# A change to a kernel

A Trainium2 kernel in raw Bass. Each change is traced through the code before it is run; then its result is given, and at the end why.

## The inputs

From the reference program:

~~~python
D_MODEL = 2048
BATCH = 1
SEQ = 256
DEPTH = 1
GRID_W = 64
CTX_LEN = 256
D_MIX = D_MODEL
HEAD_DIM = 128
D_ATTN = D_MIX // 2
N_Q_HEADS = D_ATTN // HEAD_DIM
N_KV_HEADS = 2
Q_PER_KV = N_Q_HEADS // N_KV_HEADS
D_KV = N_KV_HEADS * HEAD_DIM
WINDOW = 128
BLOCK = 128
D_GMLP = D_MIX // 4
N_GMLP_HEADS = D_GMLP // HEAD_DIM
GMLP_CHUNK = 128
D_CONV = D_MIX - D_ATTN - D_GMLP
CONV_WIDTH = 31
Q_END = D_ATTN
K_END = Q_END + D_KV
V_END = K_END + D_KV
G_END = V_END + 2 * D_GMLP
D_IN = G_END + 2 * D_CONV
N_EXPERTS = 16
N_EXPERT_GROUPS = 4
EXPERTS_PER_GROUP = N_EXPERTS // N_EXPERT_GROUPS
TOP_K = 2
D_EXPERT = 1024
ROPE_THETA = 10000.0
EPS = 1e-6
NEG_INF = -1e30
kernel_name = 'hybrid_parallel_heads_dit_block'
_drawn_inputs = setup_inputs
def setup_inputs(seed: int = 0) -> dict:
    key = jax.random.key(seed)
    ks = jax.random.split(key, 26)
    f32 = jnp.float32
    D = D_MODEL
    def nrm(k, shape, s):
        return jax.random.normal(k, shape, f32) * s
    return {
        'x': nrm(ks[0], (BATCH, SEQ, D), 1.0),
        'c': nrm(ks[1], (BATCH, D), 1.0),
        'ctx': nrm(ks[2], (BATCH, CTX_LEN, D), 1.0),
        'c_ctx': nrm(ks[3], (D,), 1.0),
        'w_mod': nrm(ks[4], (DEPTH, D, 6 * D), 0.5 * D ** -0.5),
        'b_mod': nrm(ks[5], (DEPTH, 6 * D), 0.02),
        'norm_mix_g': 1.0 + nrm(ks[6], (DEPTH, D), 0.02),
        'norm_ffn_g': 1.0 + nrm(ks[7], (DEPTH, D), 0.02),
        'w_in': nrm(ks[8], (DEPTH, D, D_IN), D ** -0.5),
        'w_out': nrm(ks[9], (DEPTH, D_MIX, D), D_MIX ** -0.5),
        'q_norm_g': 1.0 + nrm(ks[10], (DEPTH, HEAD_DIM), 0.02),
        'k_norm_g': 1.0 + nrm(ks[11], (DEPTH, HEAD_DIM), 0.02),
        'attn_sink': nrm(ks[12], (DEPTH, N_Q_HEADS), 0.5),
        'gmlp_ln_g': 1.0 + nrm(ks[13], (DEPTH, D_GMLP), 0.02),
        'gmlp_ln_b': nrm(ks[14], (DEPTH, D_GMLP), 0.02),
        'gmlp_w_s': nrm(ks[15], (DEPTH, N_GMLP_HEADS, GMLP_CHUNK, GMLP_CHUNK), GMLP_CHUNK ** -0.5),
        'gmlp_b_s': 1.0 + nrm(ks[16], (DEPTH, N_GMLP_HEADS, GMLP_CHUNK), 0.02),
        'conv_w': nrm(ks[17], (DEPTH, CONV_WIDTH, D_CONV), CONV_WIDTH ** -0.5),
        'conv_b': nrm(ks[18], (DEPTH, D_CONV), 0.02),
        'conv_ln_g': 1.0 + nrm(ks[19], (DEPTH, D_CONV), 0.02),
        'conv_ln_b': nrm(ks[20], (DEPTH, D_CONV), 0.02),
        'w_router': nrm(ks[21], (D, N_EXPERTS), D ** -0.5),
        'router_bias': nrm(ks[22], (N_EXPERTS,), 0.01),
        'w_gate': nrm(ks[23], (DEPTH, N_EXPERTS, D, D_EXPERT), D ** -0.5),
        'w_up': nrm(ks[24], (DEPTH, N_EXPERTS, D, D_EXPERT), D ** -0.5),
        'w_down': nrm(ks[25], (DEPTH, N_EXPERTS, D_EXPERT, D), D_EXPERT ** -0.5),
    }
def setup_inputs(seed=0):
    import zlib
    import numpy as np
    out = dict(_drawn_inputs(seed))
    spreads = {}
    factors = {'norm_mix_g': 5.218,
     'q_norm_g': 24.207,
     'k_norm_g': 25.789,
     'attn_sink': 8.0,
     'gmlp_ln_g': 33.024,
     'gmlp_ln_b': 34.322,
     'gmlp_b_s': 32.171,
     'conv_b': 64.0,
     'conv_ln_g': 200.0,
     'conv_ln_b': 64.0,
     'norm_ffn_g': 8.0,
     'router_bias': 7.804}
    for name, (base, spread) in spreads.items():
        noise = np.random.default_rng([zlib.crc32(name.encode()), seed]).standard_normal(out[name].shape)
        drawn = base * np.exp(spread * noise) if base else spread * noise
        out[name] = __import__('jax').numpy.asarray(drawn.astype(out[name].dtype))
    for name, factor in factors.items():
        out[name] = (out[name] * factor).astype(out[name].dtype)
    return out
~~~

## The kernel

This version passes the check below. Parts that the changes do not touch are left out, as marked.

~~~python
from contextlib import ExitStack
import numpy as np
import concourse.bass as bass
from concourse import mybir
F32 = mybir.dt.float32
I32 = mybir.dt.int32
ALU = mybir.AluOpType
ACT = mybir.ActivationFunctionType
AX = mybir.AxisListType
P = 128
D = 2048
KT = D // P
SEQ = 256
TT = SEQ // P
# ... lines 15 to 24 left out
SLOTS = 8
PRE_SLOTS = 6
HALF = D // 2
HALF_SLOTS = 4
CH = 2048
BASE, REST = 32, 64
BLK = BASE + REST
NBLK = -(-SEQ // BLK)
CAND = NBLK * NE
JOBS = NE + (2 * SEQ - NE) // BLK + 1
NUMBERS = 3 * JOBS
JCH = 24
OUT_PIECES = [(0, 0, 1024), (0, 1024, 2048), (1, 0, 1024), (1, 1024, 1536), (1, 1536, 2048)]
JPAIR = JCH // 2
FIRST_EXPERT = NE - 1
# ... lines 40 to 53 stand in the diff
    halves = {2: 0, 5: 1}
    hpos = 0
    for g in range(KV_, 7):
        for c in range(4):
            busy = (g, c) >= (Q1_, 3) and hpos < NH
            seq += [("win", g, 4 * c + i) for i in range(3)]
            if busy:
                seq.append(("head", hpos, 1))
            seq.append(("win", g, 4 * c + 3))
            if g == KV_:
                seq += [("gate", 3 * c + i) for i in range(3)]
            elif g == Q1_ and c < 2:
                seq += [("gate", 12 + 2 * c + i) for i in range(2)]
            seq += after.get((g, c), [])
            if busy:
                seq.append(("head", hpos, 2))
                hpos += 1
            if (g, c) >= (Q1_, 2) and hpos < NH:
# ... lines 72 to 85 stand in the diff
            ("route", 1)]
    for k in range(KT):
        seq.append(("first", k))
        if k in (7, 11):
            seq.append(("route", 2 if k == 7 else 3))
        if k == 9:
            seq.append(("kind",))
    return seq
SCHEDULE = make_schedule()
CHUNK_STEPS = [s for s in SCHEDULE if s[0] in ("mod", "wout", "gate") or (s[0] == "win" and s[2] % 4 == 0)]
NPRE = len(CHUNK_STEPS)
NUMBER = {s: n for n, s in enumerate(CHUNK_STEPS)}
def constants():
# ... lines 99 to 112 left out
    t = {
        "ident": p == c,
# ... lines 115 to 148 left out
CONST_AT, ALL_COLS, _ = constants()
CONST_COLS = CONST_AT["cos"][0]
def build(nc, x, ctx, params, consts, b_half, b_gate, w_mix, w_half, w_gmod, w_in, w_out, w_gate, w_up, w_down, out):
    with ExitStack() as stack:
        def sb(name, shape, dt=F32):
            return stack.enter_context(nc.sbuf_tensor(name, shape, dt))
        def sem(name):
            return stack.enter_context(nc.semaphore(name))
        ring = sb("ring", [P, SLOTS, CH])
        const = sb("const", [P, CONST_COLS])
        late = sb("late", [P, CH + PARAMS])
        rope_heads, param = late[:, 0:CH], late[:, CH:]
        big = sb("big", [P, 2 * TT * D + KT * 2 * SEQ + P])
        tokens = big[:, 0:2 * TT * D].rearrange("p (t d) -> p t d", t=2 * TT)
        nT_all = big[:, 2 * TT * D:]
        early = sb("early", [P, 2, D])
# ... lines 165 to 169 left out
        modcol = sb("modcol", [P, 5, KT, 2])
# ... lines 171 to 175 left out
        ss = sb("ss", [P, 8])
# ... lines 177 to 186 left out
        rope = rope_heads[:, 0:1024].rearrange("p (i t d) -> p i t d", i=4, t=TT)
        heads = rope_heads[:, 1024:2048]
        def k_(name):
            at, n = CONST_AT[name]
            if at >= CONST_COLS:
                return heads[:, at - CONST_COLS:at - CONST_COLS + n]
            return const[:, at:at + n]
# ... lines 194 to 196 left out
        ident, ones = k_("ident"), k_("ones")
# ... lines 198 to 203 left out
        mixT = tokens[:, TT:2 * TT, :].rearrange("p a d -> p (a d)").rearrange("p (k t) -> p k t", k=KT)
        nT = nT_all[:, 0:KT * 2 * SEQ].rearrange("p (k t) -> p k t", k=KT)
        hrT = nT_all[:, TT * D:2 * TT * D].rearrange("p (k t) -> p k t", k=KT)
# ... lines 207 to 211 left out
        xg_second = part(big, TT * D, KT * BLK).rearrange("p (k s) -> p k s", k=KT)
# ... lines 213 to 230 left out
        MORE = 2 * TT * D + TT * D + P
        job_pairs = [ring[:, i:i + 2, :].rearrange("p s n -> p (s n)") for i in (6, 0, 2, 4)]
        job_pairs += [big[:, MORE:MORE + 2 * CH], late[:, 0:2 * CH]]
        job_pairs += [nT_all[:, 0:2 * CH], big[:, TT * D:2 * TT * D], once[:]]
        total = nT_all[:, 0:TT * D].rearrange("p (t d) -> p t d", t=TT)
# ... lines 236 to 239 left out
        vbuf = bufA[:].rearrange("p (t n) -> p t n", t=TT)
        ubuf = bufB[:].rearrange("p (t n) -> p t n", t=TT)
        mix_g, ffn_g = par("gains")[:, 0:16], par("gains")[:, 16:32]
        b_s, cv_g, cv_b = par("b_s"), par("cv_g"), par("cv_b")
        b_mix = par("b_mix").rearrange("p (s k) -> p s k", s=2)
        half_slots = ring[:, PRE_SLOTS:SLOTS, :].rearrange("p s (h n) -> p (s h) n", h=2)
        ps = stack.enter_context(nc.psum_tensor("ps", [P, 8, N], F32))
        Z = [ps[:, i, :] for i in range(4)]
        S = [ps[:, 4, :], ps[:, 5, :]]
        C = [ps[:, 2, :], ps[:, 3, :]]
        T, M = ps[:, 6, :], ps[:, 7, :]
        Gb, Ub, Db = [ps[:, 1, 0:256], ps[:, 0, :]], [ps[:, 3, 0:256], ps[:, 2, :]], [ps[:, 0, :], ps[:, 2:4, :]]
# ... lines 252 to 259 stand in the diff
        shift_done = sem("shift_done")
        gate_bias_in, gate_saved = sem("gate_bias_in"), sem("gate_saved")
        first_ready, first_saved = sem("first_ready"), sem("first_saved")
        half_scaled = sem("half_scaled")
        half_free = sem("half_free")
        landed = [sem(f"landed{i}") for i in range(SLOTS)]
        job_landed = [sem(f"job_landed{i}") for i in range(len(job_pairs))]
        slot_free = sem("slot_free")
        zeroed = sem("zeroed")
        silu_done = sem("silu_done")
        sumsq_done, scaled, tokT_done = sem("sumsq_done"), sem("scaled"), sem("tokT_done")
        tokT_act, tokT_dve = sem("tokT_act"), sem("tokT_dve")
        row_done, row_saved, ext_done, modcol_saved = (sem(s) for s in (
            "row_done", "row_saved", "ext_done", "modcol_saved"))
        scale_done, nT_ready, nC_ready = sem("scale_done"), sem("nT_ready"), sem("nC_ready")
        a_saved, g_saved, conv_done = (sem(s) for s in ("a_saved", "g_saved", "conv_done"))
        csum_done, centred, csq_saved, csq_done, cnorm = (sem(s) for s in (
            "csum_done", "centred", "csq_saved", "csq_done", "cnorm"))
        conv_saved, csq_read = sem("conv_saved"), sem("csq_read")
        sq_saved, qk_read, v_saved, rope_done, headT_done, headT_saved = (sem(s) for s in (
            "sq_saved", "qk_read", "v_saved", "rope_done", "headT_done", "headT_saved"))
        score_done, neg_max, exp_done, den_done, probs_done, pT_done, pT0_saved, pT1_saved, pv_done, pv_saved = (
            sem(s) for s in ("score_done", "neg_max", "exp_done", "den_done", "probs_done", "pT_done",
                             "pT0_saved", "pT1_saved", "pv_done", "pv_saved"))
        gelu_v, v_ready, spatial_done, mixed_saved, gelu_u, gated, gatedT_done, gatedT_saved = (
            sem(s) for s in ("gelu_v", "v_ready", "spatial_done", "mixed_saved", "gelu_u", "gated",
                             "gatedT_done", "gatedT_saved"))
        bcast_done, bcast_saved = sem("bcast_done"), sem("bcast_saved")
        h_ready, hT_done, hT_saved, hsq_done, wr_ready = (sem(s) for s in (
            "h_ready", "hT_done", "hT_saved", "hsq_done", "wr_ready"))
        logit_done, logit_saved, score_saved, rbias_row, mask_ready, pos_done, cand_ready, candT_done = (
            sem(s) for s in ("logit_done", "logit_saved", "score_saved", "rbias_row", "mask_ready",
                             "pos_done", "cand_ready", "candT_done"))
        count_saved, order_done, table_oh, table_done, table_ready = (sem(s) for s in (
            "count_saved", "order_done", "table_oh", "table_done", "table_ready"))
        oh_ready, gathered, next_gathered, xg_ready, silu_saved, hidden_ready, total_ready = (sem(s) for s in (
            "oh_ready", "gathered", "next_gathered", "xg_ready", "silu_saved", "hidden_ready", "total_ready"))
        ehT_done, ehT_saved, scattered, summed = (sem(s) for s in (
            "ehT_done", "ehT_saved", "scattered", "summed"))
        outs_saved = [sem("outs0_saved"), sem("outs1_saved")]
        out_ready, out_sent = sem("out_ready"), sem("out_sent")
        dve_step, spread_saved = sem("dve_step"), sem("spread_saved")
        first_kind = sem("first_kind")
        block = stack.enter_context(nc.Block())
        def place(n):
            return (n - NPRE) % PRE_SLOTS
        def slot(n):
            return ring[:, place(n), :]
        def used_chunk(n):
            return PRE_SLOTS + n + 1
        def used(g):
            return used_chunk(NUMBER["win", g, 12])
# ... lines 312 to 316 left out
            each = next_pairs.count(s)
            return j * each + (first_pairs.count(s) - each + next_pairs[:p + 1].count(s))
        def last_use(p):
            s = next_pairs[p]
            if s in next_pairs[:p]:
                return 2 * max(q for q in range(p) if next_pairs[q] == s) + 1
            return 2 * max(q for q in range(JPAIR) if s in (first_pairs[q], next_pairs[q])) + 1 - JCH
        dve_count = [0]
        def link(ins):
            dve_count[0] += 1
            ins.then_inc(dve_step, 1)
            nc.vector.wait_ge(dve_step, dve_count[0])
# ... lines 329 to 335 stand in the diff
                    b, p, q = at
                    src = w_mix[(b * 2 + p) * 4 + q]
                elif kind == "win":
                    src = w_in[at[0] * 4 + at[1] // 4]
                elif kind == "wout":
                    src = w_out[at[0] * 4 + at[1]]
# ... lines 342 to 347 stand in the diff
                if s == 6:
                    sp.wait_ge(slot_free, used(U_))
                elif s == 8:
                    sp.wait_ge(half_free, 8)
                    sp.wait_ge(gatedT_done, 1)
                    sp.wait_ge(half_step, HALF_SLOTS + 6 * KT)
                elif s == 7:
                    sp.wait_ge(slot_free, used_out(3))
                elif s == 4:
                    sp.wait_ge(logit_done, 1)
                elif s == 5:
                    sp.wait_ge(cand_ready, 1)
                elif i < 9:
                    sp.wait_ge(slot_free, used_job(2 * s + 1 - SLOTS))
                else:
                    sp.wait_ge(slot_free, used_job(2 * first_pairs.index(s) + 1))
                sp.dma_start(job_pairs[s], weights[i // 4][FIRST_EXPERT, i % 4]).then_inc(job_landed[s], 16)
            sp.wait_ge(table_ready, 1)
            jobs = sp.value_load(n_i[0:1, NUMBERS:NUMBERS + 1], min_val=2, max_val=JOBS - 1)
            with sp.Fori(1, jobs) as j:
                e = sp.value_load(n_i[0:1, bass.ds(j, 1)], min_val=0, max_val=NE - 1)
                for i in range(JPAIR):
                    sp.wait_ge(slot_free, j * JCH + used_job(last_use(i)))
                    w = weights[i // 4][bass.ds(e, 1)].rearrange("e i p n -> (e i p) n")
                    s = next_pairs[i]
                    sp.dma_start(job_pairs[s], w[(i % 4) * P:(i % 4 + 1) * P, :]).then_inc(job_landed[s], 16)
            for q, (t, a, b) in enumerate(OUT_PIECES):
                sp.wait_ge(out_ready, q + 1)
                sp.dma_start(out[t * P:(t + 1) * P, a:b], total[:, t, a:b]).then_inc(out_sent, 16)
            sp.wait_ge(out_sent, 16 * len(OUT_PIECES))
        @block.gpsimd
        def _(pool):
            pool.memset(silu_c[:], 0.0).then_inc(zeroed, 1)
            pool.memset(yT[:], 0.0).then_inc(zeroed, 1)
# ... lines 382 to 387 stand in the diff
                pool.wait_ge(half_free, i + 1)
                pool.memset(halves[:, i % 2, :], 0.0).then_inc(half_zero, 1)
                pool.wait_ge(half_zero, i + 1)
                pool.dma_start(halves[0:1, i % 2, :], b_half[:, i * HALF:(i + 1) * HALF]).then_inc(bias_in, 16)
            def load_rows(m):
                if m % KT == 0:
                    start_half(m // KT)
                pool.wait_ge(half_step, m + 1)
                pool.dma_start(half_slots[:, m % HALF_SLOTS, :], w_half[m]).then_inc(half_in[m % HALF_SLOTS], 16)
            pool.memset(small[:, 60:61], 0.0).then_inc(half_free, 2)
            pool.memset(small[:, 59:60], 0.0).then_inc(half_step, HALF_SLOTS)
            for b in range(4):
                pool.wait_ge(scale_done, b + 1)
# ... lines 401 to 413 stand in the diff
            pe.wait_ge(const_in, 16)
            pe.wait_ge(silu_done, 1)
            for step in SCHEDULE:
                kind = step[0]
                n = NUMBER.get(step if kind != "win" else (kind, step[1], step[2] // 4 * 4))
                if n is not None:
                    pe.wait_ge(landed[place(n)], 16 * len(range(n, -1, -PRE_SLOTS)))
                if kind == "mod":
                    b, p, c4 = step[1:]
                    if c4 == 0:
                        if b:
                            pe.wait_ge(modcol_saved, 2 * b + p - 1)
                    for i in range(4):
                        mm = pe.matmul((T if p else M)[32 * i:32 * i + 32, :], silu_c[:, 4 * c4 + i, :],
                                       slot(n)[:, i * N:(i + 1) * N], start=(c4 == 0), stop=(c4 == 3))
                    mm.then_inc(slot_free, 1)
# ... lines 430 to 435 stand in the diff
                    mm.then_inc(ext_done, 1)
                elif kind == "tok":
                    t = step[1]
                    pe.wait_ge(scaled, t + 1)
                    for q in range(4):
                        if t >= 1:
                            pe.wait_ge(tokT_act if q % 2 else tokT_dve, 2 * (t - 1) + q // 2 + 1)
                        for i in range(4):
                            k = 4 * q + i
                            mm = pe.transpose(Z[q][:, i * P:(i + 1) * P], early[:, t % 2, k * P:(k + 1) * P], ident)
                        mm.then_inc(tokT_done, 1)
                elif kind == "half":
                    i = step[1]
                    pe.wait_ge(half_step, HALF_SLOTS + KT * (i + 1))
# ... lines 450 to 473 left out
                elif kind == "bcast":
# ... lines 475 to 481 left out
                elif kind == "win":
                    g, k = step[1:]
                    if k == 0:
# ... lines 485 to 487 left out
                        elif g == Q0_:
                            pe.wait_ge(rest_in, 16)
# ... lines 490 to 531 left out
                elif kind == "kT":
                    pe.wait_ge(rope_done, 2)
                    pe.wait_ge(v_saved, 2)
                    for t in range(2 * TT):
                        for h in range(NKV):
                            mm = pe.transpose(C[t // 2][:, h * SEQ + (t % 2) * P:h * SEQ + (t % 2 + 1) * P],
                                              heads[:, t * SEQ + h * HD:t * SEQ + (h + 1) * HD], ident)
                    mm.then_inc(headT_done, 1)
                elif kind == "qT":
                    pe.wait_ge(rope_done, 3 if step[1] else 1)
                    for t in range(TT):
                        for h in range(4):
                            mm = pe.transpose(S[t][:, h * P:(h + 1) * P],
                                              heads[:, t * N + h * HD:t * N + (h + 1) * HD], ident)
                    mm.then_inc(headT_done, 1)
                elif kind == "head":
                    h, part = step[1:]
                    kv = h // (NH // NKV)
                    if part == 0:
# ... lines 551 to 554 left out
                        for t in range(TT):
# ... lines 556 to 558 left out
                            mm = pe.matmul(C[t][:, (1 - t) * P:(2 - t) * P], ident, k_(f"mask{t}"),
                                           start=False, stop=True, skip_group_check=True)
                        mm.then_inc(score_done, 1)
                    elif part == 1:
# ... lines 563 to 567 left out
                        for t in range(TT):
                            for q in range(4):
                                mm = pe.transpose((C[0] if t else T)[:, q * P:(q + 1) * P],
                                                  probs[:, t, q * P:(q + 1) * P], ident)
# ... lines 572 to 579 left out
                elif kind == "spatial":
# ... lines 581 to 588 left out
                elif kind == "gated":
                    pe.wait_ge(gated, 1)
                    for t in range(TT):
                        for h in range(4):
                            mm = pe.transpose((C[0] if t else T)[:, h * P:(h + 1) * P],
                                              ubuf[:, t, h * HD:(h + 1) * HD], ident)
# ... lines 595 to 617 left out
                elif kind == "hT":
# ... lines 619 to 624 left out
                    for t in range(TT):
                        for i in range(4):
                            k = 4 * g + i
                            mm = pe.transpose((T if t else C[0])[:, i * P:(i + 1) * P], tokens[:, t, k * P:(k + 1) * P], ident)
# ... lines 629 to 650 left out
                elif kind == "route":
# ... lines 652 to 672 left out
                    elif part == 3:
                        pe.wait_ge(cand_ready, 1)
                        for t in range(TT):
                            for i in range(2):
                                mm = pe.transpose(C[0][0:CAND, (2 * t + i) * P:(2 * t + i + 1) * P],
                                                  cand[:, t, i, :], ident)
# ... lines 679 to 684 left out
                elif kind == "first":
# ... lines 686 to 692 left out
                    for t in range(TT):
                        mm = pe.matmul(bank[:, 0:BLK], tokens[:, t, k * P:(k + 1) * P], oh_rows[:, t, :],
                                       start=(t == 0), stop=(t == TT - 1))
                    mm.then_inc(gathered, 1)
                elif kind == "busy":
                    for _ in range(step[1]):
                        pe.matmul(Z[0], ident, k_("spread"), start=True, stop=True)
# ... lines 700 to 741 left out
            def gather(j, i, one_hot, adds):
# ... lines 743 to 745 left out
                for k in range(4 * i, 4 * i + 4):
                    at = k % 4 * BLK
                    for t in range(TT):
                        mm = pe.matmul(Yb[:, i, at:at + BLK], tokens[:, t, k * P:(k + 1) * P], one_hot[:, t, :],
                                       start=(t == 0), stop=(t == TT - 1))
                mm.then_inc(next_gathered, 1)
            def experts(j, parts, first=False, place=None, ahead=(0, 1)):
# ... lines 753 to 791 left out
                for i in parts:
                    for q in range(2 * (i + 1)):
                        pe.transpose(Gb[i][:, q * P:(q + 1) * P], hidden[i][:, q * P:(q + 1) * P], ident)
                for i in range(2):
                    for t in range(TT):
                        mm = pe.transpose(spreads[:, i, t * P:(t + 1) * P], oh_out[i][:, t, :], ident)
# ... lines 798 to 851 left out
                scatter(jobs, 0, parts=(0,))
                scatter(jobs, 1, ps[:, 0:4, :], parts=(0,))
            with pe.Else():
                scatter(jobs, 0)
                scatter(jobs, 1, ps[:, 0:4, :])
        @block.scalar
        def _(act):
            copy = nc.scalar.copy
            for t in range(2 * TT):
                act.dma_start(tokens[:, t, :], (x if t < TT else ctx)[(t % TT) * P:(t % TT + 1) * P, :]) \
                    .then_inc(tok_in if t < TT else ctx_in, 16)
            act.wait_ge(zeroed, 1)
# ... lines 864 to 875 stand in the diff
                    copy(nT[:, 4 * q:4 * q + 4, t * P:(t + 1) * P], Z[q].rearrange("p (k t) -> p k t", k=4)) \
                        .then_inc(tokT_act, 1)
# ... lines 878 to 885 stand in the diff
            save_rows(0, 1)
            for b in range(1, 4):
                for p in range(2):
                    act.wait_ge(ext_done, 2 * b - 1 + p)
                    save_rows(b, p)
            act.wait_ge(slot_free, used(A_))
            copy(bufA[:], ps[:, 0:2, :]).then_inc(a_saved, 1)
            act.wait_ge(slot_free, used(G_))
            act.activation(bufB[:], ps[:, 2:4, :], ACT.Sigmoid).then_inc(g_saved, 1)
            def squares(idx, bank):
                if idx:
                    act.wait_ge(rope_done, idx)
                act.activation(work[:].rearrange("p (t n) -> p t n", t=TT), ps[:, bank:bank + 2, :], ACT.Square) \
# ... lines 899 to 909 left out
            def save_qT(g):
                act.wait_ge(headT_done, 3 if g else 1)
                for t in range(TT):
                    last = copy(qT[:, 4 * g:4 * g + 4, t * P:(t + 1) * P], S[t].rearrange("p (h t) -> p h t", h=4))
                last.then_inc(headT_saved, 1)
            save_qT(0)
# ... lines 916 to 918 left out
            act.activation(w4, ps[:, 0:4, 0:SEQ], ACT.Square).then_inc(sq_saved, 1)
# ... lines 920 to 922 left out
            act.activation(bufA[:], bufB[:], ACT.Square).then_inc(csq_saved, 1)
# ... lines 924 to 932 left out
            def exps(h):
# ... lines 934 to 936 left out
                for t in range(TT):
                    act.activation(probs[:, t, :], C[t], ACT.Exp, bias=small[:, 2 + t:3 + t], scale=HD ** -0.5,
                                   accum_out=small[:, 4 + t:5 + t]).then_inc(exp_done, 1)
# ... lines 940 to 944 left out
                    act.wait_ge(pv_done, h)
                for t in range(TT):
                    act.wait_ge(pT_done, 2 * h + t + 1)
                    copy(probsT[:, :, t * P:(t + 1) * P], (C[0] if t else T).rearrange("p (k t) -> p k t", k=4)) \
                        .then_inc(pT1_saved if t else pT0_saved, 1)
            def save_pv(h):
                act.wait_ge(pv_done, h + 1)
                copy(mixT[:, h, :], C[1][:, 0:SEQ]).then_inc(pv_saved, 1)
            for h in range(NH):
                exps(h)
                if h in (2, 4):
                    conv_silu(h - 2)
# ... lines 957 to 980 stand in the diff
                if g:
                    act.wait_ge(hsq_done, 2 * g)
                for t in range(TT):
                    act.activation(probs[:, t, :], tokens[:, t, g * N:(g + 1) * N], ACT.Square,
                                   accum_out=hsq[:, t, g:g + 1]).then_inc(hsq_done, 1)
                act.wait_ge(hT_done, g + 1)
                for t in range(TT):
                    last = copy(hrT[:, 4 * g:4 * g + 4, t * P:(t + 1) * P], (T if t else C[0]).rearrange("p (k t) -> p k t", k=4))
                last.then_inc(hT_saved, 1)
                if g < 3:
                    save_half(3 + g)
            act.wait_ge(logit_saved, 1)
# ... lines 993 to 1009 left out
            def job_evac(j, parts, first=False, place=None):
# ... lines 1011 to 1016 left out
                if first:
                    act.wait_ge(slot_free, used_job(2 * first_pairs.index(6) + 1))
                    for t in range(TT):
                        last = copy(total[:, t, :], tokens[:, t, :])
# ... lines 1021 to 1058 left out
        def _(dve):
# ... lines 1060 to 1068 left out
            def save_tokT(t):
                for q in (0, 2):
                    dve.wait_ge(tokT_done, 4 * t + q + 1)
                    nc.vector.tensor_copy(nT[:, 4 * q:4 * q + 4, t * P:(t + 1) * P],
                                          Z[q].rearrange("p (k t) -> p k t", k=4)).then_inc(tokT_dve, 1)
# ... lines 1074 to 1076 left out
                tt(modcol[:, p, at], (T if p else M)[:, 0:8].rearrange("p (k r) -> p k r", r=2),
                   b_mix[:, p, at].unsqueeze(2).broadcast_to([P, 4, 2]), ALU.add).then_inc(modcol_saved, 1)
            half_count = [0]
            dve.wait_ge(silu_done, 1)
            def sum_rows(n):
                for m in range(half_count[0], half_count[0] + n):
                    if m % KT == 0:
                        dve.wait_ge(bias_in, 16 * (m // KT + 1))
                    dve.wait_ge(half_in[m % HALF_SLOTS], 16 * (m // HALF_SLOTS + 1))
                    dve.wait_ge(half_step, HALF_SLOTS + m)
                    total = halves[:, m // KT % 2, :]
                    stt(total, half_slots[:, m % HALF_SLOTS, :], silu_c[:, m % KT, 0:1], total, ALU.mult, ALU.add) \
                        .then_inc(half_step, 1)
# ... lines 1090 to 1095 stand in the diff
                    rsqrt(rs_tok[:, t:t + 2], stat[:, 0:2], stat[:, 4:6])
# ... lines 1097 to 1103 stand in the diff
            save_modcol(0, 1)
            for b in range(4):
                at = slice(4 * b, 4 * b + 4)
                dve.wait_ge(modcol_saved, 2 * b + 2)
                stt(scale_mix[:, at], modcol[:, 1, at], 1.0, mix_g[:, at].unsqueeze(2).broadcast_to([P, 4, 2]),
                    ALU.add, ALU.mult).then_inc(scale_done, 1)
                dve.wait_ge(scale_done, b + 1)
                if b == 0:
                    dve.wait_ge(tokT_act, 8)
                    dve.wait_ge(tokT_dve, 8)
# ... lines 1114 to 1120 stand in the diff
                    for i in range(2):
                        for t in range(TT):
# ... lines 1123 to 1132 stand in the diff
            def head_norm(idx):
                dve.wait_ge(sq_saved, idx + 1)
                link(nc.vector.tensor_reduce(ss[:], work[:].rearrange("p (h d) -> p h d", h=8), AX.X, ALU.add))
                link(ts(ss[:], ss[:], 1.0 / HD, EPS, ALU.mult, ALU.add))
                rsqrt(stat[:], ss[:], small[:, 8:16])
            def rotate(z, at, n_heads, table, t):
                shape = [P, n_heads, 64]
                zh = z.rearrange("p (h d) -> p h d", d=HD)
                o = heads[:, at:at + n_heads * HD].rearrange("p (h d) -> p h d", d=HD)
                w = work[:, at:at + n_heads * HD].rearrange("p (h d) -> p h d", d=HD)
                last = tt(o, zh, rope[:, table, t:t + 1, :].broadcast_to([P, n_heads, HD]), ALU.mult)
                for a, b in ((0, 64), (64, 0)):
                    last = tt(w[:, :, a:a + 64], zh[:, :, b:b + 64],
                              rope[:, table + 1, t:t + 1, a:a + 64].broadcast_to(shape), ALU.mult)
# ... lines 1147 to 1161 left out
            sum_rows(4)
# ... lines 1163 to 1180 left out
            ts(small[:, 32:33], small[:, 63:64], 1.0, None, ALU.mult).then_inc(conv_done, 1)
            head_norm(1)
            dve.wait_ge(headT_done, 1)
            dve.wait_ge(v_saved, 2)
            for t in range(TT):
                link(rotate(ps[:, t, 0:SEQ], t * SEQ, NKV, 2, t))
            for t in range(TT):
                last = tt(heads[:, N + t * SEQ:N + (t + 1) * SEQ].rearrange("p (h d) -> p h d", d=HD),
                          C[t][:, 0:SEQ].rearrange("p (h d) -> p h d", d=HD),
                          qk_gain[:, 1:2, :].broadcast_to([P, NKV, HD]), ALU.mult)
            last.then_inc(qk_read, 1)
            dve.wait_ge(qk_read, 2)
            finish_heads(N)
# ... lines 1194 to 1200 stand in the diff
            def head_max(h):
                dve.wait_ge(score_done, h + 1)
                link(nc.vector.tensor_reduce(small[:, 0:2], ps[:, 2:4, :], AX.X, ALU.max))
                ts(small[:, 2:4], small[:, 0:2], -(HD ** -0.5), neg_sink[:, h:h + 1], ALU.mult, ALU.min) \
                    .then_inc(neg_max, 1)
            def head_probs(h):
                dve.wait_ge(exp_done, 4 * h + 4)
                link(tt(small[:, 4:6], small[:, 4:6], small[:, 6:8], ALU.add))
                link(nc.vector.reciprocal(small[:, 4:6], small[:, 4:6]))
# ... lines 1210 to 1224 stand in the diff
                sum_rows(1)
                head_probs(h)
                if h == 1:
                    head_norm(2)
                elif h == 2:
                    rotate_q(2, 4)
                elif h == 6:
                    dve.wait_ge(gelu_v, 1)
                    for t in range(TT):
                        link(nc.vector.bn_stats(small[:, 16 + 6 * t:22 + 6 * t], vbuf[:, t, :]))
# ... lines 1235 to 1246 stand in the diff
                last = tt(vbuf[:, t, :].rearrange("p (h d) -> p h d", h=4),
                          (C[0] if t else T).rearrange("p (h d) -> p h d", h=4),
                          b_s.unsqueeze(2).broadcast_to([P, 4, HD]), ALU.add)
            last.then_inc(mixed_saved, 1)
            dve.wait_ge(mixed_saved, 1)
# ... lines 1252 to 1258 stand in the diff
                    dve.wait_ge(half_saved, 6)
                    link(stt(scale_ffn[:], modcol[:, 4, :, 0], 1.0, ffn_g, ALU.add, ALU.mult))
                    tt(wr_scaled[:], wr, scale_ffn[:].unsqueeze(2).broadcast_to([P, KT, NE]), ALU.mult) \
                        .then_inc(wr_ready, 1)
                    dve.wait_ge(shift_done, 1)
                    nc.vector.tensor_copy(rrow, Z[0][0:1, 0:NE]).then_inc(rbias_row, 1)
                dve.wait_ge(slot_free, used_out(g))
                b = 4 if g % 2 else 0
                for t in range(TT):
                    last = tt(work[:, t * N:(t + 1) * N], ps[:, b + t, :], gate_b[:, g * N:(g + 1) * N], ALU.mult)
                link(last)
                h_g = tokens[:, 0:TT, g * N:(g + 1) * N]
# ... lines 1271 to 1275 left out
            link(ts(stat[:, 0:2], stat[:, 0:2], 1.0 / D, EPS, ALU.mult, ALU.add))
# ... lines 1277 to 1473 left out
def kernel(**inputs):
# ... lines 1475 to 1477 left out
    w_mod, w_in = a["w_mod"].reshape(D, 6 * D), a["w_in"].reshape(D, 3584)
    b_mod = a["b_mod"].reshape(6 * D)
    def tiles(w, cols):
# ... lines 1481 to 1487 left out
    small = {
# ... lines 1489 to 1491 left out
        "b_mix": columns(b_mod[0:2 * D], 2 * KT),
# ... lines 1493 to 1502 left out
    packed = {
        "x": a["x"].reshape(SEQ, D), "ctx": a["ctx"].reshape(SEQ, D),
        "params": np.concatenate([small[k] for k, _ in PARAM_COLS], 1),
        "tables": np.concatenate([np.broadcast_to(v, (P, v.shape[1])) for v in tables.values()], 1),
        "b_half": b_mod[2 * D:6 * D].reshape(1, 4 * D),
        "b_gate": np.repeat(b_mod[5 * D:6 * D].reshape(4, N), P // 4, 0),
        "w_mix": tiles(w_mod, [p * D + b * N for b in range(4) for p in range(2)]),
        "w_half": w_mod[:, 2 * D:5 * D].reshape(KT, P, 6, HALF).transpose(2, 0, 1, 3).reshape(6 * KT, P, HALF),
        "w_gmod": w_mod[:, 5 * D:6 * D].reshape(KT, P, D),
        "w_in": tiles(w_in, [at for _, at in GROUPS]),
        "w_out": tiles(a["w_out"].reshape(D, D), [g * N for g in range(4)]),
        "w_gate": expert_tiles(a["w_gate"]), "w_up": expert_tiles(a["w_up"]),
        "w_down": a["w_down"].reshape(NE, 4, 2, P, D).transpose(0, 1, 3, 2, 4).reshape(NE, 4, P, 2 * D),
# ... lines 1516 to 1522 left out
    out = nc.dram_tensor("out_dram", (SEQ, D), F32, kind="ExternalOutput").ap()
    build(nc, *args, out)
    r = run_bass_kernel_spmd(nc, [arrays], core_ids=[0])
    return r.results[0]["out_dram"].reshape(1, SEQ, D)
~~~

## The check

Each version is built for the chip and then run in the instruction-level simulator with its race detector on. The run must end, and the outputs must be finite and agree with the reference within bounds. A version can fail by a data race, a semaphore race, a deadlock, NaN or inf, wrong values, a read of memory that it has not written, or a refusal by the build. The simulator fills memory that was never written with NaN and refuses most reads of bytes that still belong to an earlier tile.

## Change 1, to the kernel above

~~~diff
--- before.py
+++ after.py
@@ -40,14 +40,15 @@
 GROUPS = [("a", 2560), ("g", 3072), ("q0", 0), ("kv", 1024), ("q1", 512), ("v", 2048), ("u", 1536)]
 A_, G_, Q0_, KV_, Q1_, V_, U_ = range(7)
 def make_schedule():
-    seq = [("tok", 0), ("tok", 1)] + [("mod", 0, 0, c) for c in range(4)]
-    seq += [("tok", 2), ("tok", 3), ("ext", 0, 0)] + [("mod", 0, 1, c) for c in range(4)] + [("ext", 0, 1)]
+    seq = [("mod", 0, 0, c) for c in range(3)] + [("tok", 0), ("tok", 1), ("mod", 0, 0, 3)]
+    seq += [("mod", 0, 1, c) for c in range(2)] + [("tok", 2), ("tok", 3), ("ext", 0, 0)]
+    seq += [("mod", 0, 1, c) for c in range(2, 4)] + [("ext", 0, 1)]
     for b in range(4):
         mods = [("mod", b + 1, p, c) for p in range(2) for c in range(4)] if b < 3 else []
         win = [[("win", g, 4 * b + i) for i in range(4)] for g in (A_, G_, Q0_)]
-        seq += mods[0:3] + win[0]
-        seq += mods[3:6] + win[1][0:2] + [("ext", b + 1, 0)] * (b < 3) + win[1][2:4]
-        seq += mods[6:8] + win[2][0:2] + [("ext", b + 1, 1)] * (b < 3) + win[2][2:4]
+        seq += win[0] + mods[0:4]
+        seq += win[1][0:2] + [("ext", b + 1, 0)] * (b < 3) + win[1][2:4]
+        seq += mods[4:8] + win[2][0:1] + [("ext", b + 1, 1)] * (b < 3) + win[2][1:4]
     after = {
         (KV_, 1): [("qT", 0)], (Q1_, 0): [("convsum",)], (Q1_, 1): [("kT",)], (Q1_, 2): [("convsq",)], (V_, 2): [("qT", 1)],
     }
@@ -72,14 +73,14 @@
                 seq.append(("head", hpos, 0))
                 if hpos in halves:
                     seq.append(("half", halves[hpos]))
-    seq += [("spatial",), ("bcast", 0), ("bcast", 1)]
-    after = {(0, 0): [("bcast", 2), ("bcast", 3)], (0, 1): [("gated",)], (0, 3): [("half", 2)], (1, 3): [("half", 3)],
+    seq += [("spatial",), ("bcast", 0)]
+    after = {(0, 0): [("bcast", 1), ("gated",), ("bcast", 2)], (0, 1): [("bcast", 3)], (0, 3): [("half", 2)], (1, 3): [("half", 3)],
              (2, 2): [("half", 4)], (3, 1): [("half", 5)], (3, 2): [("shift",), ("logits", 0), ("logits", 1), ("logits", 2)],
              (3, 3): [("shift_rows",)]}
     for g in range(4):
         for c in range(4):
             seq.append(("wout", g, c))
-            if g and c == 0:
+            if g and c == 1:
                 seq.append(("hT", g - 1))
             seq += after.get((g, c), [])
     seq += [("busy", 2), ("hT", 3), ("busy", 1), ("logits", 3), ("gate_b", 0), ("gate_b", 1), ("busy", 4),
@@ -252,8 +253,8 @@
         spreads = ps[:, 3, :].rearrange("p (i n) -> p i n", i=2)
         Yb = ps[:, 4:8, :]
         pair = {A_: 0, G_: 2, Q0_: 4, KV_: 0, Q1_: 4, V_: 0, U_: 4}
-        par_in, const_in, tok_in, ctx_in, rest_in, misc_in = (sem(s) for s in (
-            "par_in", "const_in", "tok_in", "ctx_in", "rest_in", "misc_in"))
+        par_in, const_in, table_in, tok_in, ctx_in, rest_in, misc_in = (sem(s) for s in (
+            "par_in", "const_in", "table_in", "tok_in", "ctx_in", "rest_in", "misc_in"))
         half_in = [sem(f"half_in{i}") for i in range(HALF_SLOTS)]
         bias_in, half_zero = sem("bias_in"), sem("half_zero")
         half_step, half_done, half_saved = sem("half_step"), sem("half_done"), sem("half_saved")
@@ -329,7 +330,7 @@
         @block.sync
         def _(sp):
             sp.dma_start(param[:, 0:FIRST_PARAMS], params[:, 0:FIRST_PARAMS]).then_inc(par_in, 16)
-            sp.dma_start(const[:], consts[:, 0:CONST_COLS]).then_inc(const_in, 16)
+            sp.dma_start(ident, consts[:, 0:P]).then_inc(const_in, 16)
             for n, (kind, *at) in enumerate(CHUNK_STEPS):
                 sp.wait_ge(slot_free, n + 1)
                 if kind == "mod":
@@ -342,6 +343,8 @@
                 else:
                     src = w_gmod[at[0]]
                 sp.dma_start(slot(n), src).then_inc(landed[place(n)], 16)
+                if n == PRE_SLOTS - 1:
+                    sp.dma_start(const[:, P:], consts[:, P:CONST_COLS]).then_inc(table_in, 16)
             weights = (w_gate, w_up, w_down)
             for i in (5, 2, 0, 1, 3, 4, 6, 7, 8, 9, 10, 11):
                 s = first_pairs[i]
@@ -382,6 +385,7 @@
             pool.memset(small[:, 63:64], 0.0).then_inc(slot_free, PRE_SLOTS)
             pool.memset(small[:, 61:62], 0.0).then_inc(summed, 4)
             pool.memset(small[:, 62:63], 0.0).then_inc(scattered, 4)
+            pool.wait_ge(ctx_in, 16 * TT)
             pool.dma_start(heads[:, 0:ALL_COLS - CONST_COLS], consts[:, CONST_COLS:ALL_COLS]).then_inc(misc_in, 16)
             pool.dma_start(param[:, FIRST_PARAMS:PARAMS], params[:, FIRST_PARAMS:PARAMS]).then_inc(rest_in, 16)
             def start_half(i):
@@ -401,13 +405,9 @@
                 for k in range(4 * b, 4 * b + 4):
                     pool.tensor_scalar(nT[:, k, SEQ:2 * SEQ], nT[:, k, SEQ:2 * SEQ], scale_mix[:, k, 1:2],
                                        modcol[:, 0, k, 1:2], ALU.mult, ALU.add).then_inc(nC_ready, 1)
-                for m in range(HALF_SLOTS) if b == 0 else range(HALF_SLOTS + 3 * (b - 1), HALF_SLOTS + 3 * b):
-                    load_rows(m)
             pool.wait_ge(ext_done, 8)
             pool.dma_start(modrow[:, 1, :], b_gate[:, :]).then_inc(gate_bias_in, 16)
-            for m in range(HALF_SLOTS + 9, 5 * KT):
-                load_rows(m)
-            for m in range(5 * KT, 6 * KT):
+            for m in range(6 * KT):
                 load_rows(m)
         @block.tensor
         def _(pe):
@@ -430,6 +430,8 @@
                 elif kind == "ext":
                     b, p = step[1:]
                     pe.wait_ge(row_saved, 2 * b + p + 1)
+                    if b == 0 and p == 0:
+                        pe.wait_ge(table_in, 16)
                     for q in range(4):
                         mm = pe.matmul((T if p else M)[:, 2 * q:2 * q + 2], modrow[:, p, q * P:(q + 1) * P],
                                        k_("sel"), start=True, stop=True)
@@ -864,12 +866,13 @@
             act.wait_ge(par_in, 16)
             act.activation(silu_c[:, :, 0:2], par("c").rearrange("p (k r) -> p k r", r=2), ACT.Silu) \
                 .then_inc(silu_done, 1)
-            for t in range(2 * TT):
-                if t % TT == 0:
-                    act.wait_ge(ctx_in if t else tok_in, 16 * TT)
-                nowhere = ring[:, PRE_SLOTS + t % TT, :] if t >= TT else nT_all[:, t * D:(t + 1) * D]
-                act.activation(nowhere, tokens[:, t, :], ACT.Square,
-                               accum_out=ss[:, t:t + 1]).then_inc(sumsq_done, 1)
+            def squares_of(tiles):
+                for t in tiles:
+                    if t % TT == 0:
+                        act.wait_ge(ctx_in if t else tok_in, 16 * TT)
+                    nowhere = ring[:, PRE_SLOTS + t % TT, :] if t >= TT else nT_all[:, t * D:(t + 1) * D]
+                    act.activation(nowhere, tokens[:, t, :], ACT.Square,
+                                   accum_out=ss[:, t:t + 1]).then_inc(sumsq_done, 1)
             def save_tokT(t):
                 for q in (1, 3):
                     act.wait_ge(tokT_done, 4 * t + q + 1)
@@ -878,8 +881,10 @@
             def save_rows(b, p):
                 act.wait_ge(slot_free, used_chunk(NUMBER["mod", b, p, 3]))
                 copy(modrow[:, p, :], T if p else M).then_inc(row_saved, 1)
+            squares_of(range(TT))
             save_tokT(0)
             save_tokT(1)
+            squares_of(range(TT, 2 * TT))
             save_rows(0, 0)
             save_tokT(2)
             save_tokT(3)
@@ -957,24 +962,27 @@
                 if h == 1:
                     act.wait_ge(slot_free, used(Q1_))
                     squares(2, 4)
-                if h == 3:
-                    save_qT(1)
                 if h == 5:
                     act.wait_ge(slot_free, used(V_))
                     act.activation(bufA[:], ps[:, 0:2, :], ACT.Gelu_apprx_tanh).then_inc(gelu_v, 1)
                 if h in (2, 5):
                     save_half(h // 3)
                 save_pT(h)
+                if h == 3:
+                    save_qT(1)
                 save_pv(h)
             act.wait_ge(slot_free, used(U_))
             act.activation(bufB[:], ps[:, 4:6, :], ACT.Gelu_apprx_tanh).then_inc(gelu_u, 1)
-            for i in range(4):
+            def save_gate(i):
                 act.wait_ge(bcast_done, i + 1)
                 copy(gate_b[:, i * N:(i + 1) * N], M).then_inc(bcast_saved, 1)
+            for i in range(3):
+                save_gate(i)
             act.wait_ge(gatedT_done, 1)
             for t in range(TT):
                 last = copy(mixT[:, 8:12, t * P:(t + 1) * P], (C[0] if t else T).rearrange("p (h t) -> p h t", h=4))
             last.then_inc(gatedT_saved, 1)
+            save_gate(3)
             save_half(2)
             for g in range(4):
                 act.wait_ge(h_ready, g + 1)
@@ -1090,6 +1098,8 @@
                 half_count[0] += n
             dve.wait_ge(par_in, 16)
             for t in range(2 * TT):
+                if t == TT:
+                    save_tokT(t - 1)
                 if t % TT == 0:
                     dve.wait_ge(sumsq_done, t + TT)
                     link(ts(stat[:, 0:2], ss[:, t:t + 2], 1.0 / D, EPS, ALU.mult, ALU.add))
@@ -1097,7 +1107,7 @@
                 if t >= 2:
                     dve.wait_ge(tokT_done, 4 * (t - 1))
                 ts(early[:, t % 2, :], tokens[:, t, :], rs_tok[:, t:t + 1], None, ALU.mult).then_inc(scaled, 1)
-                if t:
+                if t % TT:
                     save_tokT(t - 1)
             save_tokT(3)
             save_modcol(0, 0)
@@ -1114,7 +1124,7 @@
                 for k in range(4 * b, 4 * b + 4):
                     ts(nT[:, k, 0:SEQ], nT[:, k, 0:SEQ], scale_mix[:, k, 0:1], modcol[:, 0, k, 0:1],
                        ALU.mult, ALU.add).then_inc(nT_ready, 1)
-                if b == 0:
+                if b == 1:
                     dve.wait_ge(misc_in, 16)
                     dve.wait_ge(rest_in, 16)
                     link(ts(neg_sink[:], sink, -1.0, None, ALU.mult))
@@ -1123,10 +1133,8 @@
                             g = qk_gain[:, i, :]
                             cs, sn = (k_(n)[:, t * HD:(t + 1) * HD] for n in ("cos", "sin"))
                             link(tt(rope[:, 2 * i, t, :], cs, g, ALU.mult))
-                            for a, b in ((0, 64), (64, 0)):
-                                link(tt(rope[:, 2 * i + 1, t, a:a + 64], sn[:, a:a + 64], g[:, b:b + 64], ALU.mult))
-                if b:
-                    sum_rows(3)
+                            for a in (0, 64):
+                                link(tt(rope[:, 2 * i + 1, t, a:a + 64], sn[:, a:a + 64], g[:, 64 - a:128 - a], ALU.mult))
                 if b < 3:
                     save_modcol(b + 1, 0)
                     save_modcol(b + 1, 1)
@@ -1194,7 +1202,7 @@
             dve.wait_ge(csum_done, 1)
             link(ts(bc[:, 0, :], T[:, 0:SEQ], 1.0 / N, None, ALU.mult))
             tt(acc, acc, bc[:, 0:1, :].broadcast_to([P, 4, SEQ]), ALU.subtract).then_inc(centred, 1)
-            sum_rows(3)
+            sum_rows(5)
             dve.wait_ge(gate_bias_in, 16)
             dve.wait_ge(slot_free, used_chunk(NUMBER["gate", KT - 1]))
             tt(modrow[:, 1, :], M, modrow[:, 1, :], ALU.add).then_inc(gate_saved, 1)
@@ -1210,15 +1218,16 @@
                 for t in range(TT):
                     last = ts(probs[:, t, :], probs[:, t, :], small[:, 4 + t:5 + t], None, ALU.mult)
                 last.then_inc(probs_done, 1)
+            sum_rows(7)
             dve.wait_ge(centred, 1)
             dve.wait_ge(csq_done, 1)
             ts(bc[:, 0, :], T[:, SEQ:N], 1.0 / N, EPS, ALU.mult, ALU.add).then_inc(csq_read, 1)
             head_max(0)
+            head_probs(0)
             dve.wait_ge(csq_read, 1)
             rsqrt(bc[:, 1, :], bc[:, 0, :], bc[:, 2, :])
-            head_probs(0)
             tt(acc, acc, bc[:, 1:2, :].broadcast_to([P, 4, SEQ]), ALU.mult).then_inc(cnorm, 1)
-            sum_rows(5)
+            sum_rows(1)
             dve.wait_ge(probs_done, 1)
             for h in range(1, NH):
                 head_max(h)
@@ -1235,12 +1244,13 @@
                         link(nc.vector.bn_aggr(small[:, 28 + 2 * t:30 + 2 * t], small[:, 16 + 6 * t:22 + 6 * t]))
                         link(ts(stat[:, t:t + 1], small[:, 29 + 2 * t:30 + 2 * t], EPS, None, ALU.add))
                     rsqrt(stat[:, 2:4], stat[:, 0:2], stat[:, 4:6])
+                elif h == 7:
                     for t in range(TT):
                         link(ts(vbuf[:, t, :], vbuf[:, t, :], small[:, 28 + 2 * t:29 + 2 * t], stat[:, 2 + t:3 + t],
                                 ALU.subtract, ALU.mult))
                     link(tt(vbuf, vbuf, gm_gb[:, 0:1, :].broadcast_to([P, TT, N]), ALU.mult))
                     tt(vbuf, vbuf, gm_gb[:, 1:2, :].broadcast_to([P, TT, N]), ALU.add).then_inc(v_ready, 1)
-                sum_rows((4, 4, 0, 4, 4, 4, 0, 4)[h])
+                sum_rows((1, 2, 1, 5, 5, 5, 0, 4)[h])
                 dve.wait_ge(probs_done, h + 1)
             dve.wait_ge(spatial_done, 1)
             for t in range(TT):
@@ -1252,7 +1262,7 @@
             dve.wait_ge(gelu_u, 1)
             tt(bufB[:], bufB[:], bufA[:], ALU.mult).then_inc(gated, 1)
             for g in range(4):
-                sum_rows((15, 16, 10, 7)[g])
+                sum_rows((15, 15, 13, 7)[g])
                 if g == 0:
                     dve.wait_ge(bcast_saved, 4)
                 if g == 3:
~~~

### Trace

1. Hunks in order.
- Schedule head: three `mod` chunks precede `tok` 0 and 1. Per block `win[0]` goes first, then four p=0 `mod`, then four p=1 `mod`. Banks M, T, Z; `slot_free`, `landed`.
- Schedule tail: `bcast`/`gated` are interleaved differently, and `hT(g-1)` follows `wout(g,1)`. Banks M, T, C[0].
- New semaphore `table_in`; `const_in` covers only `ident`, and `const[:, P:]` loads after chunk 5.
- Pool waits `ctx_in` before two DMAs; all `load_rows` come after `ext_done` 8.
- PE waits `table_in` at the first `ext`.
- Scalar: squares split in two; `save_qT(1)` after `save_pT(3)`; `save_gate(3)` after the gated copy.
- Vector: `save_tokT(1)` moved before the second `sumsq_done` wait; rope tables at b==1; inner loop variable `b` dropped; `sum_rows` counts redistributed; `head_probs(0)` before `rsqrt`; v normalisation moved to h==7.

2. Chunk numbering. `CHUNK_STEPS` and `NUMBER` derive from `SCHEDULE`. `used_chunk(n) = PRE_SLOTS + n + 1` needs chunks to finish in numbered order. Splits inside a win chunk insert only `ext`, which is no chunk, so the order holds. Chunk 0 waits 1, chunk 5 waits 6 (the pool's initial 6), and chunk 6 waits 7, meaning chunk 0 consumed. Closed.

3. Can the table DMA starve the first `ext`? It is issued after chunk n=5, which needs only the initial six. Before `ext(0,0)` PE uses mods 0,0,0..3 and 0,1,0..1, which are n=0..5. The DMA needs nothing from PE, so there is no cycle.

4. Who writes constants before they are read? `tok` transposes use `ident`; its DMA fills `const[:, 0:P]`, and `pe.wait_ge(const_in, 16)` stands first. The table puts `"ident"` first, with width P. `k_("sel")` is first read in `ext(0,0)`, after `table_in`. Later PE users follow it in program order, and other engines reach that point through `ext_done`. Any earlier use would sit in omitted lines.

5. Token start-up. Vector: `sumsq_done` 2, scale 0, scale 1, `save_tokT(0)`, then at t=2 `save_tokT(1)`, `sumsq_done` 4, `tokT_done` 4, scale 2; at t=3 `tokT_done` 8, scale 3, `save_tokT(2)`; then `save_tokT(3)`. Scalar: squares 0,1, save 0, save 1, squares 2,3, `save_rows(0,0)`, save 2, save 3. PE `tok 2` needs the saves of tile 1, and both engines do these before waiting on tile 2. `tok 3` needs the scalar save of tile 2, behind `save_rows(0,0)`, whose chunk `mod(0,0,3)` precedes `tok 2` on PE. No cycle.
Scratch: squares 0,1 write `nT_all[0:4096]`, which token saves overwrite. Those saves wait `tokT_done`, behind `scaled`, behind `sumsq_done` 2. Squares 2,3 write ring slots 6,7, not nT. Ordered.

6. M and T in the new blocks. `mod(b+1,0,0)` waits `modcol_saved` 2b+1, so `ext(b,0)` has been read from M. `mod(b+1,1,0)` waits 2b+2, so T has been read. `save_rows(b,p)` waits `ext_done` 2b-1+p, freeing that `modrow` row. For b=3, p=1: `ext_done` 6 means `ext(2,1)` is done. `ext(b+1,0)` needs row_saved 2b+3, whose four mods precede it. The part of Vector loop b+1 up to `nT_ready` needs only `ext(b+1,1)` of PE, in the preceding block. Closed.

7. Pool. Its `ctx_in` wait is met by the scalar queue's two DMAs (32). The nC loop for b=0 touches k 0..3, saved by Vector itself before `scale_done`. For b=1 (scalar-saved columns) `scale_done` 2 follows Vector's `tokT_act` 8 wait. Row loads into slots 6,7 after `ext_done` 8 lie behind the ctx squares.

8. The rope block at b==1. The old inner `for a, b` would have set b to 0 here. The new `for a in (0, 64)` uses `g[:, 64 - a:128 - a]`: a=0 gives 64:128, a=64 gives 0:64, the same pairs. b stays 1, so `save_modcol(2, ...)` follows correctly. Waits on `misc_in` and `rest_in` precede the reads. Rotation comes after this loop.

9. Row count. Old: 9+4+3+5+7 singles+20+48 = 96. New: 4+5+7+1+7 singles+(2+1+5+5+5+0+4=22)+(15+15+13+7=50) = 96 = 6*KT. Complete.

10. Could a half starve PE? Running totals: 16 before `head_max(0)`, 17, then 20, 22, 28, 34, 40, 41, 46 after h=1..7; then 61, 76, 89, 96. Half 0 needs 16 after `head(2,0)`: met. Half 1 needs 32 after `head(5,0)`: 34 by the end of h=4. Half 2 needs 48: 61, reached before Vector waits `used_out(0)`. Half 3 needs 64: 76. Half 4 needs 80: 89, reached before waiting `used_out(2)`. Half 5 needs 96: met.
Reverse direction: row 33 (h=4) needs half 0 freed, after `head(2,0)`. Rows past 48 (g=0) need half 1 freed. Rows past 64 (g=1) need half 2, after `wout(0,3)`. Rows past 80 (g=2) need half 3, after `wout(1,3)`. None of these PE steps needs the Vector group that waits. No cycle in the printed lines.

11. Heads. On PE: `head(3,1)`, `qT(1)`, `head(3,2)`, `head(4,0)`. Scalar now saves pT(3), then qT(1), then pv(3): the same order. `rope_done` 3 comes from `rotate_q(2, 4)` at h==2. Closed. `head_probs(0)` uses `small` and `probs`, not `bc`, and the `csq_read` wait still precedes `rsqrt`. At h==7 the normalisation reads `stat[2:4]` and `small[28:32]`; `head_max` and `head_probs` use `small[0:8]` and nothing printed overwrites them. `v_ready` only feeds `spatial`, after all heads.

12. Tail. Scalar: gates 0,1,2, gated copy, gate 3, half 2. PE: bcast 0, wout(0,0), bcast 1, gated, bcast 2, wout(0,1), bcast 3, wout(0,2). Gated needs `gelu_u`, already done on Scalar. Gate 2 needs bcast 2, which can at most need earlier gates. No deadlock. `hT(2)` still precedes `half 5`, and `hT(0)` precedes `half 3`, matching Scalar's order.

13. Is M still protected when `half 2` follows bcast 3? Formerly `gatedT_saved` also implied all four gate copies were finished; now gate 3 comes after it. If `half` writes M and waits only on that, the write could meet Scalar's read of the bank; the Trainium skill's PSUM page says such a meeting in one bank and quadrant is an error and is not arbitrated. The bank and further waits of `half`, and those of `bcast`, are in omitted lines, so no fault is shown.

14. Weighing. Counts total 96, no cycle appears, and each printed new access has an ordering wait. The riskiest printed new access is `k_("sel")` in `ext(0,0)`, closed by `pe.wait_ge(table_in, 16)`. The residual risk is step 13, a PSUM race, only possible. The forecast is a pass.

Verdict before the run: it passes the check (chance of passing: 66 in 100).

### Result

The version passed the check. It also gave the right result on a Trainium2 chip.

## Why change 1 passed

A near version read memory that it had not written, or went out of bounds:

~~~text
RuntimeError: Attempt to read data for sbuf tensor modcol (id: 14) accessed memory that's uninitialized
~~~

From that version to this one:

~~~diff
--- before.py
+++ after.py
@@ -1134,6 +1134,6 @@
                             cs, sn = (k_(n)[:, t * HD:(t + 1) * HD] for n in ("cos", "sin"))
                             link(tt(rope[:, 2 * i, t, :], cs, g, ALU.mult))
-                            for a, b in ((0, 64), (64, 0)):
-                                link(tt(rope[:, 2 * i + 1, t, a:a + 64], sn[:, a:a + 64], g[:, b:b + 64], ALU.mult))
+                            for a in (0, 64):
+                                link(tt(rope[:, 2 * i + 1, t, a:a + 64], sn[:, a:a + 64], g[:, 64 - a:128 - a], ALU.mult))
                 if b < 3:
                     save_modcol(b + 1, 0)
~~~

The easiest place to break is the Vector loop `for b in range(4)`, where this change moves the rope tables from `if b == 0:` to `if b == 1:`. This version builds them with `for a in (0, 64):` and `g[:, 64 - a:128 - a]`. These give the same two slice pairs as before and leave `b` alone, so `save_modcol(b + 1, 0)` and its partner save block 2.

The near version kept `for a, b in ((0, 64), (64, 0))`. A Python loop target outlives its loop, so `b` ends at 0. In the pass that began as b=1, the code then saves block 1 a second time. Block 2, `modcol[:, 0:2, 8:12]`, is not saved, while `modcol_saved` is still incremented. In the b=2 pass `dve.wait_ge(modcol_saved, 2 * b + 2)` counts increments, not blocks, so it can be met, and `stt(scale_mix[:, at], modcol[:, 1, at], ...)` reads unwritten columns. That read is the likely one: the message names only `modcol` and uninitialized memory.

In the earlier kernel the same loop stood under `if b == 0:`, where ending at 0 restored `b`. The deciding rule is Python scoping, from the code; the message confirms the effect.

The trace in hindsight. Step 8 decided it: it saw that the old loop "would have set b to 0 here" and that `save_modcol(2, ...)` now follows. Step 14 then ranked the `k_("sel")` read as riskiest instead of this.

Step 2 is false in "insert only `ext`": the later loop also inserts `("head", hpos, 1)` between win steps of one chunk; that is no chunk either, so the order stands. The row totals recount correctly: 96 before and after, with 16, 17, 20, 22, 28, 34, 40, 41, 46, 61, 76, 89, 96.

Steps 4 and 13 rested partly on left-out lines. The simulator pass found no race at the `half`/`bcast` doubt of step 13, and the chip run gave the right result; the closing line there remains unprinted.

To carry over. When a block moves to another iteration of an unrolled Python loop, check whether an inner loop reuses the outer loop variable and what value the later lines then see. A semaphore count can be met even when the wrong block was written.
